# FFN, delta-rule mixing, stick-breaking and sliding-window attention with gated output

A Trainium2 kernel in Tile, and a series of changes to it. Each change is traced through the code, then its result is given.

The kernel keeps eight [128, 512] activation tiles in `g.x` and runs the phases `ffn1`, `mix`, `ffn2` and `blk2` over them. Each product in `mm3` is three F32R matmuls on high and low parts, accumulated in PSUM tiles of the pools `ax` (six slots) and `mm` (two slots). In `blk2`, `sb_keys` projects and splits keys into `kz` and queries into `qh` and `ql`, the generator `sb_head` runs each head in three stages, and `swa_unit` does the windowed heads. Later `mh` tiles are collected in `ms`, and `out_tile` multiplies all eight by the output weights. Semaphores and slots are assigned by the framework: tiles of one tag share the pool's `bufs` slots, take them in order of first write, and give them back after their last access.

## The inputs

The reference program's inputs, by name, type and shape:

~~~text
x: float32 [1, 512, 1024]
ffn1_norm: float32 [1, 1024]
ffn1_w_gate: float32 [1, 1024, 2816]
ffn1_w_up: float32 [1, 1024, 2816]
ffn1_w_down: float32 [1, 2816, 1024]
mix_norm: float32 [1, 1024]
w_in: float32 [1, 1024, 3080]
gm_ln_g: float32 [1, 512]
gm_ln_b: float32 [1, 512]
gm_w_s: float32 [1, 8, 128, 128]
gm_b_s: float32 [1, 8, 128]
dn_conv_w: float32 [1, 4, 1536]
dn_a_log: float32 [1, 4]
dn_dt_bias: float32 [1, 4]
dn_norm: float32 [1, 128]
w_out: float32 [1, 1024, 1024]
ffn2_norm: float32 [1, 1024]
ffn2_w_gate: float32 [1, 1024, 2816]
ffn2_w_up: float32 [1, 1024, 2816]
ffn2_w_down: float32 [1, 2816, 1024]
final_norm: float32 [1024]
meta_tokens_2: float32 [16, 1024]
norm_gain_2: float32 [1, 1024]
w_in_2: float32 [1, 1024, 6400]
w_branch_sb_2: float32 [1, 512, 1024]
w_branch_swa_2: float32 [1, 1024, 1024]
w_out_2: float32 [1, 1024, 1024]
attn_sinks_2: float32 [1, 16]
final_norm_gain_2: float32 [1024]
~~~

## The kernel

This version passes the check below. Parts that the changes do not touch are left out, as marked.

~~~python
import math
from contextlib import ExitStack
import numpy as np
import concourse.bass as bass
import concourse.tile as tile
from concourse import mybir
F32 = mybir.dt.float32
F32R = mybir.dt.float32r
BF16 = mybir.dt.bfloat16
U8 = mybir.dt.uint8
AF = mybir.ActivationFunctionType
ALU = mybir.AluOpType
AX = mybir.AxisListType
PSUM = bass.MemoryType.PSUM
P = 128
T = 512
D = 1024
KT = 8
NF = 22
EPS = 1e-6
H = 4
NB = 4
SH = 8
L2 = 640
XW = 528
NEG = -1.0e30
FILL = (2, 4, 8, 10)
DEL = (3, 1)
GY = 2
LAG = 4
LAG_SB = 1
GA, GB, GC, GD, NPRE, GS = 1, 4, 4, 2, 2, 8
def mat_consts():
    t = np.arange(P)
    same = (t[:, None] // 64) == (t[None, :] // 64)
    a1 = ((t[:, None] <= t[None, :]) & same).astype(np.float32)
    a2 = ((t[:, None] > t[None, :]) & same).astype(np.float32)
    mats = {"ident": np.eye(P, dtype=np.float32), "a1": a1, "a2": a2}
    for s in (1, 2, 4, 8, 16, 32):
        blk = t // s
        up = (blk[:, None] % 2 == 0) & (blk[None, :] == blk[:, None] + 1)
        mats[f"sib{s}"] = up.astype(np.float32)
    mats["sib1"] = -mats["sib1"]
    mats["mle"] = (t[:, None] <= t[None, :]).astype(np.float32)
    mats["mgt"] = (t[:, None] > t[None, :]).astype(np.float32)
    mats["mlt"] = (t[:, None] < t[None, :]).astype(np.float32)
    mats["ntri"] = -(t[:, None] > t[None, :]).astype(np.float32)
    mats["ntrim"] = -((t[:, None] > t[None, :]) & (t[:, None] // 16 == t[None, :] // 16)).astype(np.float32)
    mats["nones"] = -np.ones((P, P), np.float32)
    hp = np.zeros((P, 2, P), np.float32)
    for h in range(SH):
        hp[32 * (h % 4), h // 4, 16 * h:16 * h + 16] = 1.0
    mats["hpat"] = hp.reshape(P, 2 * P)
    mats["sbneg"] = np.where(t[:, None] >= t[None, :], NEG, 0.0).astype(np.float32)
    padneg = np.zeros((P, P), np.float32)
    padneg[:, :112] = NEG
    mats["padneg"] = padneg
    mats["cmask"] = np.stack([(t < 64), (t >= 64)], 1).astype(np.float32)
    return mats
MATS = mat_consts()
MAT_OFF = {}
_o = 0
for _n, _m in MATS.items():
    MAT_OFF[_n] = (_o, _m.shape[1])
    _o += _m.shape[1]
MAT_W = _o
def rope_tables():
    half = 32
    inv = (np.float32(10000.0) ** (-np.arange(half, dtype=np.float32) / np.float32(half))).astype(np.float32)
    pos = np.concatenate([16 + np.arange(T), np.arange(16)]).astype(np.float32)
    ang = (pos[None, :] * inv[:, None]).astype(np.float32)
    cos = np.cos(ang).astype(np.float32)
    sin = np.sin(ang).astype(np.float32)
    c = np.concatenate([cos] * 4, 0)
    s = np.concatenate([-sin, sin, -sin, sin], 0)
    return np.ascontiguousarray(np.concatenate([c, s], 1))
COLS = {}
# ... lines 78 to 82 left out
COL_W = _o
ROWS = {}
# ... lines 85 to 88 left out
ROW_W = _o
DBG = None
def dbg(nc, name, tiles):
    if DBG is not None:
        for n, t in enumerate(tiles):
            nc.sync.dma_start(DBG["d_" + name][:, n, :], t)
class Ctx:
    pass
def build(tc, i, o, phases=("ffn1", "mix", "ffn2", "blk2")):
# ... lines 98 to 100 left out
    with ExitStack() as ctx:
        g.cst = ctx.enter_context(tc.tile_pool(name="cst", bufs=1))
        g.wp = ctx.enter_context(tc.tile_pool(name="wp", bufs=3))
        g.xp = ctx.enter_context(tc.tile_pool(name="xp", bufs=32))
        g.tp = ctx.enter_context(tc.tile_pool(name="tp", bufs=3))
        axp = ctx.enter_context(tc.tile_pool(name="ax", bufs=6, space=PSUM))
        mmp = ctx.enter_context(tc.tile_pool(name="mm", bufs=2, space=PSUM))
        def aux(name, shape=(P, T)):
            return axp.tile(list(shape), F32, name=name, tag="ax")
        def mm():
            return mmp.tile([P, T], F32, name="mm", tag="mm")
        g.aux, g.mm, g.bank = aux, mm, 0
        def any_bank():
            g.bank = (g.bank + 1) % 4
            return mm() if g.bank == 1 else aux("mmx")
        g.any = any_bank
        def tmp(name, shape=(P, T)):
            return g.tp.tile(list(shape), F32, name=name, tag="tmp")
        def xs(name, dt=F32, shape=(P, XW)):
            return g.xp.tile(list(shape), dt, name=name, tag="x")
        g.tmp, g.xs = tmp, xs
        g.x = [g.cst.tile([P, T], F32, name=f"x{k}") for k in range(KT)]
        g.cols = g.cst.tile([P, COL_W], F32, name="cols")
        nc.sync.dma_start(g.cols, i["cols"])
        def load_x(k):
            nc.sync.dma_start(g.x[k], i["xT"][:, k, :])
        def col(name, a=0, b=None):
            o_, w_ = COLS[name]
            return g.cols[:, o_ + a:o_ + (a + 1 if b is None else b)]
        g.col = col
        g.ones = g.cst.tile([P, P], F32, name="ones")
        nc.vector.memset(g.ones, 1.0)
        g.eps = g.cst.tile([P, 1], F32, name="eps")
        nc.vector.memset(g.eps, EPS)
        g.lnq = g.cst.tile([P, 1], F32, name="lnq")
        nc.vector.memset(g.lnq, -0.5 * math.log(128.0))
        g.xh, g.xl = [None] * KT, [None] * KT
        g.accA = g.cst.tile([P, T], F32, name="accA")
        g.accB = g.cst.tile([P, T], F32, name="accB")
        g.gf2 = g.cst.tile([P, 8], F32, name="gf2")
        nc.vector.tensor_mul(g.gf2, col("final_norm", 0, 8), col("norm_gain_2", 0, 8))
        seg = {"mode": None, "load": None, "acts": []}
        NOSYNC = mybir.DependencyInfo(mybir.DependencyClass.NoSync, mybir.DependencyReason.DATA)
        TABLE = {AF.Ln: "natural_log_exp_and_others", AF.Exp: "natural_log_exp_and_others",
                 AF.Silu: "silu_and_others", AF.Gelu_apprx_tanh: "gelu_apprx_tanh_and_others",
                 AF.Sigmoid: "sigmoid_and_others"}
        def act(out, in_, func, **kw):
            mode = TABLE.get(func)
            if mode is not None and mode != seg["mode"]:
                ld = nc.scalar.preload_act_table_set(mode)
                for a in seg["acts"]:
                    tc.add_manual_dep(ld.ins, a.ins.name, NOSYNC, reason="table")
                seg["mode"], seg["load"], seg["acts"] = mode, ld, []
            r = nc.scalar.activation(out=out, in_=in_, func=func, **kw)
            if mode is not None:
                tc.add_manual_dep(r.ins, seg["load"].ins.name, NOSYNC, reason="table")
                seg["acts"].append(r)
            return r
        g.act = act
        def weight_load(src, n):
            raw = g.wp.tile([P, 1024], F32, name="wraw", tag="wraw")
            nc.sync.dma_start(raw[:, :n], src)
            return raw
        def weight(src, n):
            raw = weight_load(src, n)
            hi = g.wp.tile([P, 1024], F32R, name="whi", tag="whi")
            lo = g.wp.tile([P, 1024], F32R, name="wlo", tag="wlo")
            nc.scalar.copy(out=hi[:, :n], in_=raw[:, :n])
            nc.vector.tensor_sub(lo[:, :n], raw[:, :n], hi[:, :n].bitcast(F32))
            return hi, lo
        g.weight = weight
        def mm3(ps, wh, wl, xh, xl, first, last):
            nc.tensor.matmul(ps, lhsT=wh, rhs=xh, start=first, stop=False)
            nc.tensor.matmul(ps, lhsT=wh, rhs=xl, start=False, stop=False)
            nc.tensor.matmul(ps, lhsT=wl, rhs=xh, start=False, stop=last)
        g.mm3 = mm3
        def split_x(d, gain):
            g.xh[d], g.xl[d] = xs(f"xh{d}", F32R), xs(f"xl{d}", F32R)
            g.act(out=g.xh[d][:, :T], in_=g.x[d], func=AF.Copy, scale=gain)
            nc.vector.scalar_tensor_tensor(out=g.xl[d][:, :T], in0=g.x[d], scalar=gain,
                                           in1=g.xh[d][:, :T].bitcast(F32), op0=ALU.mult, op1=ALU.subtract)
        def split_meta(d):
            m, gain = g.meta[:, d, :], col("norm_gain_2", d)
            nc.scalar.activation(out=g.xh[d][:, T:], in_=m, func=AF.Copy, scale=gain)
            nc.vector.scalar_tensor_tensor(out=g.xl[d][:, T:], in0=m, scalar=gain,
                                           in1=g.xh[d][:, T:].bitcast(F32), op0=ALU.mult, op1=ALU.subtract)
        def sum_sq(d, acc, scale=1.0):
            if d == 0:
                g.act(out=acc, in_=g.x[d], func=AF.Square, scale=scale)
            else:
                sq = tmp("sq")
                g.act(out=sq, in_=g.x[d], func=AF.Square, scale=scale)
                nc.gpsimd.tensor_add(acc, acc, sq)
        g.sum_sq = sum_sq
        def prep(gain):
            def post(d):
                split_x(d, col(gain, d))
                sum_sq(d, g.accA)
            return post
        def post2(d):
            split_x(d, g.gf2[:, d:d + 1])
            split_meta(d)
            sum_sq(d, g.accA)
            sum_sq(d, g.accB, col("final_norm", d))
        def rstd(src, dst, n, scale, bias=None):
            t = tmp("lnrow")
            g.act(out=t[:, :n], in_=src, func=AF.Ln, bias=g.eps, scale=scale)
            if bias is None:
                g.act(out=dst, in_=t[:, :n], func=AF.Exp, scale=-0.5)
            else:
                g.act(out=dst, in_=t[:, :n], func=AF.Exp, scale=-0.5, bias=bias)
# ... lines 212 to 219 left out
        if order[0] == "ffn1":
            def start():
                raws = []
                load_x(0)
                for nm in ("wg", "wu"):
                    raws.append(weight_load(i["f1" + nm][0], D))
                    load_x(len(raws))
                for k in range(3, KT):
                    load_x(k)
                hi = [g.wp.tile([P, 1024], F32R, name="whi", tag="whi") for _ in raws]
                lo = [g.wp.tile([P, 1024], F32R, name="wlo", tag="wlo") for _ in raws]
# ... lines 231 to 243 left out
        else:
# ... lines 245 to 247 left out
            if not gain:
                blk2_consts(g, ctx)
            for k in range(KT):
                split_x(k, col(gain, k) if gain else g.gf2[:, k:k + 1])
# ... lines 252 to 257 left out
        for n, ph in enumerate(order):
            if g.first is None:
                g.first = firsts[ph]() if ph in firsts else []
            def nxt(d, last=order[n + 1:n + 2]):
                if last:
                    posts[last[0]](d)
            def ahead(last=order[n + 1:n + 2]):
                g.first = firsts[last[0]]() if last else None
            if ph == "ffn1":
                ffn(g, "f1", nxt, ahead, start)
            elif ph == "ffn2":
                if n + 1 < len(order):
                    blk2_consts(g, ctx)
                ffn(g, "f2", nxt, ahead)
            elif ph == "mix":
# ... lines 273 to 278 left out
def slots(tc, ctx, name, n):
    pool = ctx.enter_context(tc.tile_pool(name=name, bufs=n))
    def s(nm, dt=F32, shape=(P, T)):
        return pool.tile(list(shape), dt, name=nm, tag="s")
    return s
def ffn(g, pre, post, ahead, start=None):
    nc, tc, i = g.nc, g.tc, g.i
    half = NF // 2
    with ExitStack() as ctx:
        s_ = slots(tc, ctx, pre + "s", 32)
        R = s_("R")
        def both():
            hl = g.first
            for k in range(KT):
                yield [x[0] for x in hl], [x[1] for x in hl]
# ... lines 294 to 306 left out
        for c in range(2):
            gs = []
            for f in range(half):
                F = c * half + f
# ... lines 311 to 340 left out
def mix(g, post, ahead):
    nc, tc, i = g.nc, g.tc, g.i
    with ExitStack() as ctx:
        cp = ctx.enter_context(tc.tile_pool(name="mcp", bufs=1))
        sm = ctx.enter_context(tc.tile_pool(name="msm", bufs=2))
        lp = ctx.enter_context(tc.tile_pool(name="mlp", bufs=3))
        s_ = slots(tc, ctx, "ms", 17)
        mm = g.mm
        def aux(name, shape=(P, 4, P)):
            return g.aux(name, shape)
        mat = cp.tile([P, 3 * P], F32, name="mats")
        nc.gpsimd.dma_start(mat, i["mats"][:, :3 * P])
        masks = cp.tile([P, 6, P], BF16, name="masks")
# ... lines 354 to 357 left out
        rows = cp.tile([P, ROW_W], F32, name="rows")
        nc.gpsimd.dma_start(rows, i["rows"])
        wsT = cp.tile([P, 8, P], F32, name="wsT")
        nc.gpsimd.dma_start(wsT, i["wsT"])
        nc.gpsimd.memset(wsT[64:128, :, 0:64], 0.0)
        def M(name):
            o_, w_ = MAT_OFF[name]
            return mat[:, o_:o_ + w_]
        def M4(name):
            return M(name).unsqueeze(1).to_broadcast([P, 4, P])
        def sib4(lv):
            return masks[:, lv:lv + 1, :].to_broadcast([P, 4, P])
        def row(name):
            o_, w_ = ROWS[name]
            return rows[:, o_:o_ + w_]
        def f2(t):
            return t.rearrange("p h d -> p (h d)")
        def weave(*gens):
            gens = list(gens)
            while gens:
                for x in list(gens):
                    if next(x, gens) is gens:
                        gens.remove(x)
        def chain(*parts):
            for x in parts:
                x = x()
                yield
                if x is not None:
                    yield from x
        def after(n, gen):
            for _ in range(n):
                yield
            yield from gen
        def steps(gen, n):
            while True:
                for _ in range(n):
                    if next(gen, gen) is gen:
                        return
                yield
        R = cp.tile([P, T], F32, name="Rm")
        Rc = cp.tile([P, 4], F32, name="Rc")
        def factors():
            ps = aux("psn", (P, T))
            nc.tensor.matmul(ps, lhsT=g.ones, rhs=g.accA, start=True, stop=True)
            pc = aux("psc", (P, 4))
            for n in range(NB):
                nc.tensor.matmul(pc[:, n:n + 1], lhsT=g.accA[:, n * P:(n + 1) * P], rhs=g.ones[:, 0:1],
                                 start=True, stop=True)
            g.rstd(pc, Rc, 4, 1.0 / D)
            g.rstd(ps, R, T, 1.0 / D)
        def chan_tiles(specs):
            w = g.weight(specs[0][0], D)
            for j, (_, sink) in enumerate(specs):
                hi, lo = w
                if j + 1 < len(specs):
                    w = g.weight(specs[j + 1][0], D)
                pm = mm()
# ... lines 415 to 421 left out
        class Alt:
            n = 0
            def tile(self, shape, dt, name, tag):
                Alt.n += 1
                return mm() if Alt.n % 4 < 2 else aux("tps", (P, T))
        zt = [g.xs("zt") for n in range(NB)]
        ba = cp.tile([P, NB, 8], F32, name="ba")
        def z_sink(hf, n, ps):
            if hf == 0:
                g.act(out=zt[n][:, 0:260], in_=ps, func=AF.Silu, scale=Rc[:, n:n + 1])
            else:
                g.act(out=zt[n][:, 260:512], in_=ps[:, 0:252], func=AF.Silu, scale=Rc[:, n:n + 1])
                nc.vector.tensor_scalar_mul(ba[:, n, :], ps[:, 252:260], Rc[:, n:n + 1])
# ... lines 435 to 439 left out
        def z4(n):
            return zt[n][:, :T].rearrange("p (h d) -> p h d", h=H)
        for n in range(NB):
            nc.gpsimd.tensor_mul(z4(n), z4(n), row("dn_norm").unsqueeze(1).to_broadcast([P, H, P]))
        qT, kT, vT = (lp.tile([P, 4, T], F32, name=nm, tag="l") for nm in ("qT", "kT", "vT"))
# ... lines 445 to 457 left out
        weave(chan_tiles([(i["wqkv"][ct], conv_sink(ct)) for ct in (4, 5, 6, 7, 0, 1, 2, 3)]))
        u = [g.xs("u") for t in range(4)]
        va = [g.xs("va")[:, :T] for n in range(NB)]
        def v_sink(hf, n, ps):
            nc.scalar.activation(out=va[n][:, hf * 256:(hf + 1) * 256], in_=ps, func=AF.Copy, scale=Rc[:, n:n + 1])
        def u_sink(ct):
            return lambda pm: nc.vector.tensor_mul(u[ct][:, :T], pm, R)
        def more_proj():
            yield from chan_tiles([(i["wqkv"][ct], conv_sink(ct)) for ct in (8, 9, 10, 11)]
                                  + [(i["wu"][ct], u_sink(ct)) for ct in range(4)])
            yield from tok_parts(g, Alt(), "wv", 2, 256, blocks, v_sink)
        proj = more_proj()
        def l2norm():
            pend = []
            def finish(tt, h, bias, pq):
                rq = s_("rq")
                g.rstd(pq, rq, T, 1.0, bias)
                nc.vector.tensor_mul(tt[:, h, :], tt[:, h, :], rq)
            for (tt, bias) in ((kT, None), (qT, g.lnq)):
                for h in range(H):
# ... lines 478 to 482 left out
                    yield
                    if len(pend) > 2:
                        finish(*pend.pop(0))
                        yield
# ... lines 487 to 489 left out
        def small(nm, w=16):
            return cp.tile([P, w], F32, name=nm)
        yv, ab, ln1, beta, graw = small("yv", 32), small("ab", 32), small("ln1", 32), small("beta"), small("graw")
        ea, eg, gc, bgc, dec = small("ea"), small("eg", 32), small("gc"), small("bgc"), small("dec")
        def v4(t, a, b):
            return t[:, a:b].rearrange("p (n h) -> p n h", n=NB)
# ... lines 496 to 522 left out
        def c4(t, n):
            return t[:, n * 4:(n + 1) * 4].unsqueeze(2).to_broadcast([P, 4, P])
        def wt(nm):
            return s_(nm, F32, (P, 4, P))
        def wx(nm):
            return g.xs(nm, F32, (P, 4, P))
        def tr4(nm, src):
            p = aux(nm)
            for h in range(H):
                nc.tensor.transpose(p[:, h, :], src(h), M("ident"))
            return p
        st_ = [dict() for n in range(NB)]
        state = {"S": None}
        gl = cp.tile([P, NB, H, 2], F32, name="gl")
# ... lines 537 to 573 left out
            def sib(lv):
                return masks[:, lv:lv + 1, :].to_broadcast([P, 2, P])
            def half(nm):
                return aux(nm, (P, 2, P))
# ... lines 578 to 631 left out
        def scan(n):
# ... lines 633 to 635 left out
            for c in range(2):
                rs = slice(c * 64, c * 64 + 64)
                S = state["S"]
# ... lines 639 to 660 left out
        def outp(n):
# ... lines 662 to 678 left out
            ss = sm.tile([P, 4], F32, name="ss", tag="ss")
# ... lines 680 to 687 left out
            for h in range(H):
                if n == 0:
                    yh[h], yl[h] = g.xs("yh", F32R), g.xs("yl", F32R)
                nc.scalar.copy(out=yh[h][:, b], in_=py[:, h, :])
                nc.vector.tensor_sub(yl[h][:, b], py[:, h, :], yh[h][:, b].bitcast(F32))
        def gelu():
# ... lines 694 to 696 left out
            mv = cp.tile([P, NB, 2], F32, name="mv")
            for n in range(NB):
                st = sm.tile([P, 6], F32, name="st", tag="st")
# ... lines 700 to 702 left out
            rs = cp.tile([P, NB], F32, name="rs")
# ... lines 704 to 712 left out
        def gating():
            for t in range(4):
# ... lines 715 to 722 left out
                nc.vector.tensor_mul(f2(ya), f2(ya), u[t][:, :T])
                h_, l_ = g.xs("yah", F32R), g.xs("yal", F32R)
                nc.scalar.copy(out=h_[:, :T], in_=f2(ya))
                nc.vector.tensor_sub(l_[:, :T], f2(ya), h_[:, :T].bitcast(F32))
# ... lines 727 to 750 left out
        def some(n):
            for _ in range(n):
                next(outA, None)
                yield
        def vsilu():
            for h in range(H):
                g.act(out=vT[:, h, :], in_=vT[:, h, :], func=AF.Silu)
                yield
        weave(chain(gates, l2norm, lambda: early(0), lambda: early(1)), steps(proj, FILL[0]))
        weave(inverse(0), inverse(1), chain(lambda: proj, vsilu, lambda: tokens(0), gelu, lambda: early(2)))
        weave(chain(lambda: late(0), lambda: scan(0)), chain(lambda: tokens(1), gating, lambda: early(3)),
              after(DEL[0], inverse(2)))
# ... lines 763 to 770 left out
def tok_parts(g, mmp, key, nhalf, w, cols, sink, first=None):
    nc = g.nc
    nblk = len(cols)
    per = 1024 // w
    for hf in range(nhalf):
        pss = [mmp.tile([P, T], F32, name="mm", tag="mm") for n in range(nblk)]
# ... lines 777 to 792 left out
def tok_product(*a):
    for _ in tok_parts(*a):
        pass
def blk2_consts(g, ctx):
    nc, tc, i = g.nc, g.tc, g.i
    cp = g.b2 = ctx.enter_context(tc.tile_pool(name="bcp", bufs=1))
    def cload(name, dt=F32):
        o_, w_ = MAT_OFF[name]
        t = cp.tile([P, w_], F32, name=name) if dt == F32 else g.tmp(name, (P, w_))
        nc.gpsimd.dma_start(t, i["mats"][:, o_:o_ + w_])
        if dt == F32:
            return t
        r = cp.tile([P, w_], dt, name=name + "r")
        nc.vector.tensor_copy(out=r, in_=t)
        return r
    g.meta = cp.tile([P, KT, 16], F32, name="meta")
    nc.gpsimd.dma_start(g.meta, i["metaT"])
    consts = [cload("ident")]
    consts += [cload(n, BF16) for n in ("mle", "mgt", "ident", "sbneg", "padneg")]
    consts.append(cload("mlt", U8))
    consts += [cload(n, F32R) for n in ("ntri", "nones", "ntrim")]
    consts.append(cload("hpat"))
    accM = cp.tile([P, P], F32, name="accM")
    nc.vector.memset(accM, 1.0)
    for k in range(KT):
        m = g.meta[:, k, :]
        if k == 0:
            nc.vector.tensor_mul(accM[:, 112:], m, m)
        else:
            sq = g.tmp("msq", (P, 16))
            nc.vector.tensor_mul(sq, m, m)
            nc.vector.tensor_add(accM[:, 112:], accM[:, 112:], sq)
    g.b2c = consts + [accM]
def blk2(g, o):
    nc, tc, i = g.nc, g.tc, g.i
    col = g.col
    with ExitStack() as ctx:
        cp = g.b2
        ident, mle, mgt, identb, sbneg, padneg, mlt8, ntri, nones, ntrim, hpat, accM = g.b2c
        sm = ctx.enter_context(tc.tile_pool(name="bsm", bufs=4))
        kp = ctx.enter_context(tc.tile_pool(name="bkp", bufs=8))
        op = ctx.enter_context(tc.tile_pool(name="bop", bufs=12))
        mm, aux = g.mm, g.aux
        def kx(name, dt=F32R, shape=(P, L2)):
            return kp.tile(list(shape), dt, name=name, tag="k")
        def ob(name, dt=F32):
            return op.tile([P, T], dt, name=name, tag="o")
        def xs(name, dt=F32, shape=(P, T)):
            return g.xs(name, dt, shape)
        R12 = cp.tile([P, XW], F32, name="R12")
        RC = cp.tile([P, 5], F32, name="RC")
        vsw = cp.tile([P, 5, P], F32, name="vsw")
        def proj(ct, n=T):
            wh, wl = g.weight(i["w2"][ct], D)
            parts = [(0, n)] if n <= T else [(0, n // 2), (n // 2, n)]
            pms = [mm() for _ in parts]
            for k in range(KT):
                s = slice(k * P, (k + 1) * P)
                for pm, (a, b) in zip(pms, parts):
                    g.mm3(pm[:, :b - a], wh[:, s], wl[:, s], g.xh[k][:, a:b], g.xl[k][:, a:b], k == 0, k == KT - 1)
            return [(pm[:, :b - a], a, b) for pm, (a, b) in zip(pms, parts)]
        def split(src, h_, l_):
            nc.scalar.copy(out=h_, in_=src)
            nc.vector.tensor_sub(l_, src, h_.bitcast(F32))
        osb, osw = [], []
        def sw_evac(pm):
            qf = ob("sqf")
            nc.vector.scalar_tensor_tensor(out=qf, in0=pm, scalar=0.125, in1=R12[:, :T], op0=ALU.mult, op1=ALU.mult)
            osw.append(qf)
        ws = g.first
        pms = [mm() for _ in range(2)]
        for k in range(KT):
            s = slice(k * P, (k + 1) * P)
            for pm, (wh, wl) in zip(pms, ws):
                g.mm3(pm, wh[:, s], wl[:, s], g.xh[k][:, :T], g.xl[k][:, :T], k == 0, k == KT - 1)
        pA, pB, pM = aux("pA"), aux("pB"), aux("pM", (P, 16))
        nc.tensor.matmul(pA, lhsT=g.ones, rhs=g.accA, start=True, stop=True)
        nc.tensor.matmul(pB, lhsT=g.ones, rhs=g.accB, start=True, stop=True)
        nc.tensor.matmul(pM, lhsT=g.ones, rhs=accM[:, 112:], start=True, stop=True)
        pC = aux("pC", (P, 9))
        for n in range(NB):
            b = slice(n * P, (n + 1) * P)
            nc.tensor.matmul(pC[:, n:n + 1], lhsT=g.accA[:, b], rhs=g.ones[:, 0:1], start=True, stop=True)
            nc.tensor.matmul(pC[:, 4 + n:5 + n], lhsT=g.accB[:, b], rhs=g.ones[:, 0:1], start=True, stop=True)
        nc.tensor.matmul(pC[:, 8:9], lhsT=accM, rhs=g.ones[:, 0:1], start=True, stop=True)
        def two_norms(pA, pB, r1, r12, n):
            la, t = g.tmp("la"), g.tmp("tb")
            g.act(out=la[:, :n], in_=pA, func=AF.Ln, bias=g.eps, scale=1.0 / D)
            g.act(out=r1, in_=la[:, :n], func=AF.Exp, scale=-0.5)
            nc.vector.tensor_mul(t[:, :n], pB, r1)
            nc.vector.tensor_mul(t[:, :n], t[:, :n], r1)
            g.act(out=t[:, :n], in_=t[:, :n], func=AF.Ln, bias=g.eps, scale=1.0 / D)
            g.act(out=r12, in_=t[:, :n], func=AF.Exp, scale=-0.5)
            nc.vector.tensor_mul(r12, r12, r1)
        R1 = g.accB
        r1c = cp.tile([P, 4], F32, name="r1c")
        two_norms(pC[:, 0:4], pC[:, 4:8], r1c, RC[:, 1:5], 4)
        two_norms(pA, pB, R1, R12[:, :T], T)
        g.rstd(pM, R12[:, T:], 16, 1.0 / D)
        g.rstd(pC[:, 8:9], RC[:, 0:1], 1, 1.0 / D)
        for pm in pms:
            sw_evac(pm)
        with ExitStack() as sctx:
            sb_ = slots(tc, sctx, "bsb", 12)
            rows = [sb_("rows") for _ in range(2)]
            for t_ in rows:
                nc.gpsimd.memset(t_, 0.0)
            vsb = [sb_("vsb") for n in range(5)]
            def v_sink(hf, n, ps):
                r = RC[:, n:n + 1]
                if hf == 0:
                    nc.scalar.activation(out=vsb[n][:, 0:320], in_=ps, func=AF.Copy, scale=r)
                else:
                    nc.scalar.activation(out=vsb[n][:, 320:512], in_=ps[:, 0:192], func=AF.Copy, scale=r)
                    nc.vector.tensor_scalar_mul(vsw[:, n, :], ps[:, 192:320], r)
            class Five:
                n = 0
                def tile(self, shape, dt, name, tag):
                    Five.n += 1
                    return mm() if Five.n % 5 in (1, 2) else aux("vps")
            tok_product(g, Five(), "wv2", 2, 320, [400, 0, 128, 256, 384], v_sink)
            kzs = [[kx("kz") for e in range(2)] for j in range(2)]
            zms = sb_("zms")
            def parts(src, r, cols, dst, c):
                other = slice(64 - r.start, 128 - r.start)
                nc.scalar.copy(out=dst[r, c], in_=src[r, cols])
                nc.vector.tensor_sub(dst[other, c], src[r, cols], dst[r, c].bitcast(F32))
            def sb_keys(t):
                kz = kzs[t % 2]
                kf = g.xs("kf")
                for pm, a, b in proj(4 + t, XW):
                    nc.vector.tensor_mul(kf[:, a:b], pm, R12[:, a:b])
                for e in range(2):
                    r = slice(64 * e, 64 * e + 64)
                    c = T + (2 * t + e) * 16
                    nc.gpsimd.memset(kz[e][:, T:].bitcast(F32), 0.0)
                    parts(kf, r, slice(0, T), kz[e], slice(0, T))
                    parts(kf, r, slice(T, XW), kz[e], slice(c, c + 16))
                qf = g.tmp("qf")
                (pm, _, _), = proj(t)
                nc.vector.scalar_tensor_tensor(out=qf, in0=pm, scalar=0.125, in1=R12[:, :T], op0=ALU.mult,
                                               op1=ALU.mult)
                qs = []
                for e in range(2):
                    r, other = slice(64 * e, 64 * e + 64), slice(64 - 64 * e, 128 - 64 * e)
                    qh, ql = kx("qh")[:, :T], sb_("ql", F32R)
                    nc.scalar.copy(out=qh[r, :], in_=qf[r, :])
                    nc.gpsimd.dma_start(qh[other, :], qh[r, :])
                    nc.vector.tensor_sub(ql[r, :], qf[r, :], qh[r, :].bitcast(F32))
                    nc.gpsimd.dma_start(ql[other, :], ql[r, :])
                    qs.append((qh, ql))
                return kz, qs
            def sw_query(t):
                (pm, _, _), = proj(12 + t)
                sw_evac(pm)
            def head(h, *a):
                heads.append(sb_head(g, nc, h, *a, vsb, rows, osb[h // 2], aux, xs, ntri, nones, identb, sbneg))
                next(heads[-1])
                if len(heads) > 1:
                    next(heads[0])
            def value():
                if len(heads) > 1:
                    next(heads.pop(0), None)
            heads = []
            nxt = sb_keys(0)
            for t in range(4):
                kz, qs = nxt
                osb.append(ob("osb"))
                head(2 * t, kz[0], qs[0])
                if t < 3:
                    nxt = sb_keys(t + 1)
                zm = aux("zm")
                for e in range(2):
                    for j in range(2):
                        nc.tensor.matmul(zm, lhsT=kz[e][:, T:], rhs=qs[e][j], start=(e + j == 0), stop=(e + j == 2))
                if t == 0:
                    nc.vector.tensor_copy(out=zms, in_=zm)
                else:
                    nc.vector.tensor_add(zms, zms, zm)
                if t > 0:
                    sw_query(2 * t)
                value()
                head(2 * t + 1, kz[1], qs[1])
                if t > 0:
                    sw_query(2 * t + 1)
                value()
            next(heads[0])
            swk = xs("skf", F32, (P, XW))
            for pm, a, b in proj(20, XW):
                nc.vector.tensor_mul(swk[:, a:b], pm, R12[:, a:b])
            next(heads.pop(0), None)
            lbm, shm, slm = softplus_parts(g, xs, zms, 0, T)
            cm = aux("cm")
            nc.tensor.matmul(cm, lhsT=hpat[:, :P], rhs=rows[0], start=True, stop=False)
            nc.tensor.matmul(cm, lhsT=hpat[:, P:], rhs=rows[1], start=False, stop=False)
            nc.tensor.matmul(cm, lhsT=ntrim, rhs=shm, start=False, stop=False)
            nc.tensor.matmul(cm, lhsT=ntrim, rhs=slm, start=False, stop=True)
            nc.vector.tensor_add(lbm, lbm, cm)
            g.act(out=lbm, in_=lbm, func=AF.Exp)
            vbd = xs("vbd")
            nc.gpsimd.memset(vbd, 0.0)
            for h in range(SH):
                nc.sync.dma_start(vbd[h * 16:(h + 1) * 16, h * 64:(h + 1) * 64],
                                  vsb[0][112:128, h * 64:(h + 1) * 64])
            for t in range(4):
                pm = aux("om")
                nc.tensor.matmul(pm, lhsT=vbd[:, t * P:(t + 1) * P], rhs=lbm, start=True, stop=True)
                nc.vector.tensor_add(osb[t], osb[t], pm)
        def gate_raw(ct):
            if ct in raw:
                return raw[ct]
            t_ = xs("gt")
            (pm, _, _), = proj(ct)
            nc.vector.tensor_mul(t_, pm, R12[:, :T])
            return t_
        order = [22 + n for n in range(12)] + [c + n for n in range(NPRE) for c in (34, 42)]
        raw = {}
        def gate_steps():
            w = g.weight(i["w2"][order[0]], D)
            for n, ct in enumerate(order):
                (wh, wl), pm = w, mm()
                if n + 1 < len(order):
                    w = g.weight(i["w2"][order[n + 1]], D)
                for k in range(KT):
                    s = slice(k * P, (k + 1) * P)
                    g.mm3(pm, wh[:, s], wl[:, s], g.xh[k][:, :T], g.xl[k][:, :T], k == 0, k == KT - 1)
                    if k < KT - 1:
                        yield
                raw[ct] = xs("gt")
                nc.vector.tensor_mul(raw[ct], pm, R12[:, :T])
                yield
        gate = gate_steps()
        def some(n):
            for _ in range(n):
                next(gate, None)
        with ExitStack() as sctx:
            sw_ = slots(tc, sctx, "bsw", 12)
            def swap_halves(dst, src):
                for a in range(4):
                    b = a ^ 1
                    nc.sync.dma_start(dst[32 * a:32 * a + 32], src[32 * b:32 * b + 32])
            cos, sin = xs("cos", F32, (P, XW)), xs("sin", F32, (P, XW))
            nc.gpsimd.dma_start(cos, i["rope"][:, 0:XW])
            nc.gpsimd.dma_start(sin, i["rope"][:, XW:2 * XW])
            kf, ksw = swk, xs("sks", F32, (P, XW))
            swap_halves(ksw, kf)
            some(GS)
            nc.vector.tensor_mul(kf, kf, cos)
            nc.gpsimd.tensor_mul(ksw, ksw, sin)
            nc.vector.tensor_add(kf, kf, ksw)
            k0 = xs("kf0", F32, (P, XW))
            for a in range(2):
                nc.scalar.copy(out=k0[64 * a:64 * a + 64, :], in_=kf[0:64, :])
            nc.scalar.copy(out=kf[0:64, :], in_=kf[64:128, :])
            kAB = []
            for full in (k0, kf):
                kh, kl = kx("kabh"), kx("kabl")
                for t_ in (kh, kl):
                    nc.gpsimd.memset(t_[:, 0:112].bitcast(F32), 0.0)
# ... lines 1052 to 1054 left out
            def rotate(t):
                qf, qw = osw[t], sw_("sqs")
                swap_halves(qw, qf)
                nc.vector.tensor_mul(qf, qf, cos[:, :T])
# ... lines 1059 to 1072 left out
            for t in range(8):
                rot = rotate(t + 2) if t + 2 < 8 else iter(())
                kv = t // 4
                for bp in range(2):
                    next(rot, None)
                    units.append(swa_unit(g, nc, t, bp, kAB[kv], qs[t], vsw, kv, osw[t], aux, sw_, sm, ident,
                                          identb, padneg, mle, mgt, mlt8))
                    next(units[-1])
                    some(GA)
                    if len(units) > LAG:
                        next(units.pop(0), None)
                        some(GB)
# ... lines 1085 to 1087 left out
            while 33 not in raw:
                some(1)
        with ExitStack() as sctx:
            s_ = slots(tc, sctx, "bs2", 12)
            ys = []
            for n, src in enumerate(osb + osw):
                sg = g.tmp("sg")
                g.act(out=sg, in_=raw[22 + n], func=AF.Sigmoid)
                nc.gpsimd.tensor_mul(src, src, raw[22 + n])
                nc.vector.tensor_mul(src, src, sg)
                h_, l_ = xs("yh", F32R), s_("yl", F32R)
                split(src, h_, l_)
                ys.append((h_, l_))
# ... lines 1101 to 1103 left out
            for d in range(KT):
# ... lines 1105 to 1118 left out
                nc.vector.tensor_add(t1, t1, t2)
                h_, l_ = kx("mh")[:, :T], ob("ml", F32R)
                split(t1, h_, l_)
                ms.append((h_, l_))
# ... lines 1123 to 1128 left out
            def out_tile(d, w, pm, c):
                for k in range(KT):
                    s = slice(k * P, (k + 1) * P)
                    g.mm3(pm, w[0][:, s], w[1][:, s], ms[k][0][:, c], ms[k][1][:, c], k == 0, k == KT - 1)
                nc.vector.tensor_add(g.x[d][:, c], pm, g.x[d][:, c])
            def gain_tile(d, c):
                if gained[d] is None:
                    gained[d] = xs("xg")
                nc.scalar.activation(out=gained[d][:, c], in_=g.x[d][:, c], func=AF.Copy,
                                     scale=col("final_norm_gain_2", d))
# ... lines 1139 to 1144 left out
            for hf in range(2):
# ... lines 1146 to 1157 left out
                for j in range(KT // 2):
                    y = xs("yo", F32, (P, 2, 256))
                    for e in range(2):
                        (nc.gpsimd if j == 1 else nc.vector).tensor_mul(y[:, e, :], gained[2 * j + e][:, c], R3[:, c])
                    (nc.sync if j % 2 == 0 else nc.scalar).dma_start(o["out"][:, 2 * j:2 * j + 2, c], y)
UNITS = [[(0, 0, 512)], [(1, 0, 384)], [(3, 128, 128), (2, 256, 256)]]
def sb_head(g, nc, h, kz, q, vsb, rows, ot, aux, xs, ntri, nones, identb, sbneg):
    qh, ql = q
    lb_, sh_, sl_ = [None] * 3, [None] * 3, [None] * 3
    for ui in (2, 1, 0):
        z = aux("z")
        for kt, c0, w in UNITS[ui]:
            kk = slice(kt * P, (kt + 1) * P)
            zr, qq = (z[:, 0:256], slice(256, T)) if kt == 3 else (z[:, c0:c0 + w], slice(T - w, T))
            nc.tensor.matmul(zr, lhsT=kz[:, kk], rhs=qh[:, qq], start=True, stop=False)
            nc.tensor.matmul(zr, lhsT=kz[:, kk], rhs=ql[:, qq], start=False, stop=False)
            nc.tensor.matmul(z[:, c0:c0 + P], lhsT=identb, rhs=sbneg, start=False, stop=True)
        lb_[ui], sh_[ui], sl_[ui] = softplus_parts(g, xs, z, *COLS_OF[ui])
        if ui == 2:
            for t_ in (sh_[2], sl_[2]):
                nc.gpsimd.memset(t_[:, 0:P].bitcast(F32), 0.0)
    yield
    for ui in (2, 1, 0):
        pc = aux("pc")
        a, b = COLS_OF[ui]
        after = AFTER[ui]
        nc.tensor.matmul(pc[:, a:b], lhsT=ntri, rhs=sh_[ui][:, a:b], start=True, stop=False)
        nc.tensor.matmul(pc[:, a:b], lhsT=ntri, rhs=sl_[ui][:, a:b], start=False, stop=False)
        for j, (u2, a2, b2, d) in enumerate(after):
            dst = pc[:, d:d + b2 - a2]
            nc.tensor.matmul(dst, lhsT=nones, rhs=sh_[u2][:, a2:b2], start=False, stop=False)
            nc.tensor.matmul(dst, lhsT=nones, rhs=sl_[u2][:, a2:b2], start=False, stop=(j == len(after) - 1))
        w_ = lb_[ui]
        nc.vector.tensor_add(w_[:, a:b], w_[:, a:b], pc[:, a:b])
        g.act(out=w_[:, a:b], in_=w_[:, a:b], func=AF.Exp)
        if ui == 0:
            tot = g.tmp("tot")
            rr = slice(32 * (h % 4), 32 * (h % 4) + 1)
            nc.gpsimd.tensor_add(tot[0:1, :], sh_[0][0:1, :T].bitcast(F32), sl_[0][0:1, :T].bitcast(F32))
            nc.vector.tensor_sub(rows[h // 4][rr, :], pc[0:1, :], tot[0:1, :])
    yield
    r = slice(64 * (h % 2), 64 * (h % 2) + 64)
    hd = slice(h * 64, h * 64 + 64)
    po = aux("po")
    for ui in range(3):
        for kt, c0, w in reversed(UNITS[ui]):
            nc.tensor.matmul(po[r, T - w:], lhsT=vsb[kt + 1][:, hd], rhs=lb_[ui][:, c0:c0 + w],
                             start=(kt == 0), stop=(kt == 3))
    nc.scalar.copy(out=ot[r, :], in_=po[r, :])
COLS_OF = [(0, 512), (0, 384), (128, 512)]
AFTER = [[(1, 0, 384, 128), (2, 256, 512, 256), (2, 0, 256, 256)],
         [(2, 256, 512, 128), (2, 0, 256, 128)],
         [(2, 0, 256, 256)]]
def softplus_parts(g, xs, z, c0, c1):
    nc = g.nc
    r = slice(c0, c1)
    a, sp = xs("a"), xs("spz")
    hi, lo = xs("sph", F32R), xs("spl", F32R)
    g.act(out=a[:, r], in_=z[:, r], func=AF.Abs)
    g.act(out=a[:, r], in_=a[:, r], func=AF.Exp, scale=-1.0)
# ... lines 1218 to 1223 left out
def swa_unit(g, nc, t, bp, kab, q2, vsw, kv, ot, aux, s_, sm, ident, identb, padneg, mle, mgt, mlt8):
    def b4(m):
        return m.unsqueeze(1).to_broadcast([P, 4, P])
# ... lines 1227 to 1240 left out
    mx = sm.tile([P, 4], F32, name="mx", tag="mx")
    nm = sm.tile([P, 4], F32, name="nm", tag="nm")
    es = sm.tile([P, 4], F32, name="es", tag="es")
    sums = sm.tile([P, 4], F32, name="sums", tag="sums")
    rc = sm.tile([P, 4], F32, name="rc", tag="rc")
    def two(x):
        return x.rearrange("p (a b) -> p a b", a=2)
# ... lines 1248 to 1275 left out
def lay_cols(v):
    return np.ascontiguousarray(np.asarray(v).reshape(-1, P).T)
def lay_w(w):
    K, Mc = w.shape
    return np.ascontiguousarray(w.reshape(K // P, P, Mc // P, P).transpose(2, 1, 0, 3).reshape(Mc // P, P, K))
def lay_tok(w, nh):
    K, Mc = w.shape
    n = Mc // nh
    return np.ascontiguousarray(w.reshape(K // P, P, nh, n).transpose(2, 1, 0, 3).reshape(nh, P, (K // P) * n))
def layout(inp):
# ... lines 1286 to 1288 left out
    conv = inp["dn_conv_w"][0]
    parts = [lay_cols(inp["ffn1_norm"][0]), lay_cols(inp["mix_norm"][0]), lay_cols(inp["ffn2_norm"][0]),
             lay_cols(inp["final_norm"]), lay_cols(inp["norm_gain_2_2"][0]) if "norm_gain_2_2" in inp
             else lay_cols(inp["norm_gain_2"][0]), lay_cols(inp["final_norm_gain_2"]),
             conv.reshape(4, 12, P).transpose(2, 1, 0).reshape(P, 48)]
    parts += [np.broadcast_to(np.tile(inp["dn_a_log"][0], 4)[None], (P, 16)),
              np.broadcast_to(np.tile(inp["dn_dt_bias"][0], 4)[None], (P, 16)),
              np.broadcast_to(inp["attn_sinks_2"][0][None], (P, 16))]
    a["cols"] = np.ascontiguousarray(np.concatenate(parts, 1))
    bs = np.repeat(inp["gm_b_s"][0].reshape(4, 2, 1, P), 64, axis=2).reshape(4, P, P).transpose(1, 0, 2).reshape(P, 512)
    a["rows"] = np.ascontiguousarray(np.concatenate(
# ... lines 1300 to 1323 left out
def kernel(**inputs):
# ... lines 1325 to 1328 left out
    i = {n: nc.dram_tensor(n, a.shape, mybir.dt.from_np(a.dtype), kind="ExternalInput").ap()
         for n, a in arrays.items()}
    o = {"out": nc.dram_tensor("out", (P, KT, T), F32, kind="ExternalOutput").ap()}
# ... lines 1332 to 1337 left out
~~~

## The check

Each version is built for the chip and then run in the instruction-level simulator with its race detector on. The run must end, and the outputs must be finite and agree with the reference within bounds. A version can fail by a data race (a PSUM bank conflict among them), a semaphore race, a deadlock, NaN or inf, wrong values, a read of memory that it has not written, or a refusal by the build. The simulator fills memory that was never written with NaN and refuses most reads of bytes that still belong to an earlier tile. Tile gives a tile its slot at its first write; tiles of one tag take their slots in the order in which the code first writes them, while other ready work may be reordered; a deadlock over slots is found when the kernel is built.

## Change 1, to the kernel above

~~~diff
--- before.py
+++ after.py
@@ -830,7 +830,7 @@
         cp = g.b2
         ident, mle, mgt, identb, sbneg, padneg, mlt8, ntri, nones, ntrim, hpat, accM = g.b2c
         sm = ctx.enter_context(tc.tile_pool(name="bsm", bufs=4))
-        kp = ctx.enter_context(tc.tile_pool(name="bkp", bufs=8))
+        kp = ctx.enter_context(tc.tile_pool(name="bkp", bufs=4))
         op = ctx.enter_context(tc.tile_pool(name="bop", bufs=12))
         mm, aux = g.mm, g.aux
         def kx(name, dt=F32R, shape=(P, L2)):
~~~

The change lowers the `bkp` pool behind `kx` from eight slots to four and leaves every `kx` allocation as it was. Two things are to be checked: whether the four `kz` tiles and the `qh` tiles of successive `sb_keys` calls can each get a slot while earlier ones are still to be read, and whether the `mh` tiles in `ms` can all stay live until `out_tile` has read them.

`kzs = [[kx("kz") for e in range(2)] for j in range(2)]` makes four tiles, and each `sb_keys(t)` adds two `qh`. First writes of tag `k` run: two of `kzs[0]`, two `qh` of t = 0, two of `kzs[1]`, two `qh` of t = 1. The first four fill the pool. After `sb_keys`, the `qh` of t = 0 are read only by heads 0 and 1 and the first `zm`, all against `kzs[0]`, so they are released and `kzs[1]` takes their slots.

Now `nc.scalar.copy(out=qh[r, :], in_=qf[r, :])` of t = 1 needs a fifth slot. `kzs[1]` is read by `head(2 * t, kz[0], qs[0])` at t = 1, which needs this same `qh`. `kzs[0]` is written and read again at t = 2, against `qh` tiles whose first writes stand behind the waiting one. None of the four can be released, and the circle is closed.

The `mh` place is short too: `out_tile` reads eight tiles and four slots exist. Those first writes come later on the same tag, so `qh` stops first.

Verdict: it deadlocks.

Result: the version deadlocked.

~~~text
DeadlockException: Deadlock detected!
Tile qh_8637 (needed by I-8639, InstTensorCopy from kernel.py::939) is waiting for a slot of tag 'k' of pool 'bkp' (bufs=4); all of that tag's slots are held by kz_8365, kz_8366, kz_8367, kz_8368.
Tile mm_8898 (needed by I-8899, InstMatmult from kernel.py::173) is waiting for a slot of tag 'mm' (without tag= or offset=, a tile's tag is its name) of pool 'mm' (bufs=2); all of that tag's slots are held by mm_8829, mm_8830.
Tile whi_9184 (needed by I-9186, InstTensorCopy from kernel.py::168) is waiting for a slot of tag 'whi' (without tag= or offset=, a tile's tag is its name) of pool 'wp' (bufs=3); all of that tag's slots are held by whi_8894, whi_8944, whi_9063.
[cut]
~~~

## Change 2, to the kernel above

~~~diff
--- before.py
+++ after.py
@@ -830,7 +830,7 @@
         cp = g.b2
         ident, mle, mgt, identb, sbneg, padneg, mlt8, ntri, nones, ntrim, hpat, accM = g.b2c
         sm = ctx.enter_context(tc.tile_pool(name="bsm", bufs=4))
-        kp = ctx.enter_context(tc.tile_pool(name="bkp", bufs=8))
+        kp = ctx.enter_context(tc.tile_pool(name="bkp", bufs=4))
         op = ctx.enter_context(tc.tile_pool(name="bop", bufs=12))
         mm, aux = g.mm, g.aux
         def kx(name, dt=F32R, shape=(P, L2)):
@@ -893,7 +893,7 @@
         for pm in pms:
             sw_evac(pm)
         with ExitStack() as sctx:
-            sb_ = slots(tc, sctx, "bsb", 12)
+            sb_ = slots(tc, sctx, "bsb", 16)
             rows = [sb_("rows") for _ in range(2)]
             for t_ in rows:
                 nc.gpsimd.memset(t_, 0.0)
@@ -935,7 +935,7 @@
                 qs = []
                 for e in range(2):
                     r, other = slice(64 * e, 64 * e + 64), slice(64 - 64 * e, 128 - 64 * e)
-                    qh, ql = kx("qh")[:, :T], sb_("ql", F32R)
+                    qh, ql = sb_("qh", F32R), sb_("ql", F32R)
                     nc.scalar.copy(out=qh[r, :], in_=qf[r, :])
                     nc.gpsimd.dma_start(qh[other, :], qh[r, :])
                     nc.vector.tensor_sub(ql[r, :], qf[r, :], qh[r, :].bitcast(F32))
~~~

The change cuts the `bkp` pool from eight slots to four, raises the `bsb` pool from twelve to sixteen, and allocates `qh` with `sb_` instead of `kx`. Two things are to be checked: whether sixteen `bsb` slots hold `rows`, `vsb`, `zms` and the overlapping `qh` and `ql` tiles, and whether four `bkp` slots hold every `mh` tile that `out_tile` reads.

Tag `s` of `bsb` is first written by 2 `rows`, 5 `vsb`, four `qh`/`ql` tiles of t = 0, four of t = 1, then `zms`: 2 + 5 + 4 + 4 + 1 = 16. The four of t = 2 follow the release of t = 0's, which after `sb_keys` only heads 0 and 1 and the first `zm` read. Those reads need nothing of t = 2, so sixteen slots suffice. Memory shrinks: 4 × 640 × 4 bytes leave `bkp`, 4 × 512 × 4 join `bsb`.

Tag `k` now serves four `kz`, then two `kabh` and two `kabl`, then `kx("mh")` once per `d in range(KT)`, eight times. Four `mh` fill the pool, and `split(t1, h_, l_)` for the fifth has to wait.

A slot returns after the last read of its tile. Every `out_tile` call runs `for k in range(KT)` into one `pm`, which is emptied only after `k == KT - 1`. With `ms[4]` unwritten no call passes k = 3, so no `pm` is emptied, the PSUM slots that `pm` can take fill, and later calls never make their reads of `ms[0]` to `ms[3]`. The four slots stay held: a deadlock.

Verdict: it deadlocks.

Result: the version deadlocked.

~~~text
DeadlockException: Deadlock detected!
Tile mh_11921 (needed by I-11923, InstTensorCopy from kernel.py::855) is waiting for a slot of tag 'k' of pool 'bkp' (bufs=4); all of that tag's slots are held by mh_11487, mh_11546, mh_11671, mh_11796.
Tile whi_12419 (needed by I-12421, InstTensorCopy from kernel.py::168) is waiting for a slot of tag 'whi' (without tag= or offset=, a tile's tag is its name) of pool 'wp' (bufs=3); all of that tag's slots are held by whi_12310, whi_12345, whi_12382.
Tile wraw_12528 (needed by I-12529, InstDMACopy from kernel.py::162) is waiting for a slot of tag 'wraw' (without tag= or offset=, a tile's tag is its name) of pool 'wp' (bufs=3); all of that tag's slots are held by wraw_12417, wraw_12454, wraw_12491.
[cut]
~~~

## Change 3, to the kernel above

~~~diff
--- before.py
+++ after.py
@@ -27,6 +27,7 @@
 FILL = (2, 4, 8, 10)
 DEL = (3, 1)
 GY = 2
+FQ = (0, 1, 0, 1, 1, 1, 1, 1)
 LAG = 4
 LAG_SB = 1
 GA, GB, GC, GD, NPRE, GS = 1, 4, 4, 2, 2, 8
@@ -918,16 +919,6 @@
                 nc.scalar.copy(out=dst[r, c], in_=src[r, cols])
                 nc.vector.tensor_sub(dst[other, c], src[r, cols], dst[r, c].bitcast(F32))
             def sb_keys(t):
-                kz = kzs[t % 2]
-                kf = g.xs("kf")
-                for pm, a, b in proj(4 + t, XW):
-                    nc.vector.tensor_mul(kf[:, a:b], pm, R12[:, a:b])
-                for e in range(2):
-                    r = slice(64 * e, 64 * e + 64)
-                    c = T + (2 * t + e) * 16
-                    nc.gpsimd.memset(kz[e][:, T:].bitcast(F32), 0.0)
-                    parts(kf, r, slice(0, T), kz[e], slice(0, T))
-                    parts(kf, r, slice(T, XW), kz[e], slice(c, c + 16))
                 qf = g.tmp("qf")
                 (pm, _, _), = proj(t)
                 nc.vector.scalar_tensor_tensor(out=qf, in0=pm, scalar=0.125, in1=R12[:, :T], op0=ALU.mult,
@@ -941,10 +932,21 @@
                     nc.vector.tensor_sub(ql[r, :], qf[r, :], qh[r, :].bitcast(F32))
                     nc.gpsimd.dma_start(ql[other, :], ql[r, :])
                     qs.append((qh, ql))
+                kz = kzs[t % 2]
+                kf = g.xs("kf")
+                for pm, a, b in proj(4 + t, XW):
+                    nc.vector.tensor_mul(kf[:, a:b], pm, R12[:, a:b])
+                for e in range(2):
+                    r = slice(64 * e, 64 * e + 64)
+                    c = T + (2 * t + e) * 16
+                    nc.gpsimd.memset(kz[e][:, T:].bitcast(F32), 0.0)
+                    parts(kf, r, slice(0, T), kz[e], slice(0, T))
+                    parts(kf, r, slice(T, XW), kz[e], slice(c, c + 16))
                 return kz, qs
-            def sw_query(t):
-                (pm, _, _), = proj(12 + t)
-                sw_evac(pm)
+            def sw_queries(n):
+                for _ in range(n):
+                    (pm, _, _), = proj(12 + len(osw))
+                    sw_evac(pm)
             def head(h, *a):
                 heads.append(sb_head(g, nc, h, *a, vsb, rows, osb[h // 2], aux, xs, ntri, nones, identb, sbneg))
                 next(heads[-1])
@@ -969,12 +971,10 @@
                     nc.vector.tensor_copy(out=zms, in_=zm)
                 else:
                     nc.vector.tensor_add(zms, zms, zm)
-                if t > 0:
-                    sw_query(2 * t)
+                sw_queries(FQ[2 * t])
                 value()
                 head(2 * t + 1, kz[1], qs[1])
-                if t > 0:
-                    sw_query(2 * t + 1)
+                sw_queries(FQ[2 * t + 1])
                 value()
             next(heads[0])
             swk = xs("skf", F32, (P, XW))
~~~

The change makes `sb_keys` project and split the query before the key, and replaces `sw_query` by `sw_queries`, which follows `FQ` and takes its index from `len(osw)`. Two things are to be checked: whether the `bkp` slots serve `qh` and `kz` in their new order of first writes, and whether `osw` receives each remaining query once and in order before `rotate` reads it.

First writes of tag `k` now run: two `qh` of t = 0, two of `kzs[0]`, two `qh` of t = 1, two of `kzs[1]`. That is 8 tiles for `bufs=8`, so none waits. At t = 2 the two new `qh` take the slots of t = 0's, whose last readers are heads 0 and 1 and the first `zm`; of tag `k` those need only `kzs[0]` and queries already written. `kzs[0]` itself is rewritten in place after these reads. At t = 3 the `qh` of t = 1 are released in the same way by heads 2 and 3 and the second `zm`, so every write gets its slot.

`osw` starts with two entries from `for pm in pms:`. `FQ` sums to 6: one query at index 1, one at index 3, and one each at 4 to 7. `proj(12 + len(osw))` is evaluated before `sw_evac` appends, so it projects 14, 15, 16, 17, 18, 19, each once and ascending. Tag `o` then holds 4 `osb` and 8 `osw`, its twelve slots exactly. `rotate` belongs to the following block, where all eight entries exist.

Verdict: it passes the check.

Result: the version passed the check.

## Change 4, on top of change 3

~~~diff
--- before.py
+++ after.py
@@ -831,7 +831,7 @@
         cp = g.b2
         ident, mle, mgt, identb, sbneg, padneg, mlt8, ntri, nones, ntrim, hpat, accM = g.b2c
         sm = ctx.enter_context(tc.tile_pool(name="bsm", bufs=4))
-        kp = ctx.enter_context(tc.tile_pool(name="bkp", bufs=8))
+        kp = ctx.enter_context(tc.tile_pool(name="bkp", bufs=4))
         op = ctx.enter_context(tc.tile_pool(name="bop", bufs=12))
         mm, aux = g.mm, g.aux
         def kx(name, dt=F32R, shape=(P, L2)):
~~~

The change lowers the `bkp` pool from eight slots to four, with `sb_keys` still writing its `qh` tiles before its `kz` tiles. Two things are to be checked: whether every `qh` and `kz` first write can get a slot while `kzs` tiles are kept for later rounds, and whether all the `mh` tiles in `ms` can be held together for `out_tile`.

In the version it starts from, the first writes of tag `k` run: two `qh` of t = 0, two of `kzs[0]`, two `qh` of t = 1, two of `kzs[1]`. The first four fill the four slots. Heads 0 and 1 and the first `zm` read t = 0's `qh` against `kzs[0]` only, so both `qh` are released, and the two `qh` of t = 1 take their slots.

Next `nc.gpsimd.memset(kz[e][:, T:].bitcast(F32), 0.0)` makes the first write to `kzs[1]` and needs a fifth slot. The two `qh` are released only after heads 2 and 3 and the second `zm`, and each of those multiplies them by the unwritten `kzs[1]`. The two `kzs[0]` tiles are used again at t = 2, with `qh` tiles whose first writes are queued behind this memset. All four holders wait on the waiter.

The `mh` tiles are a second shortage: eight are read by `out_tile` over `range(KT)`, with four slots. Their first writes come after `kzs[1]` on this tag, so the build stops here.

Verdict: it deadlocks.

Result: the version deadlocked.

~~~text
DeadlockException: Deadlock detected!
Tile kz_8367 (needed by I-8639, InstMemset from kernel.py::942) is waiting for a slot of tag 'k' of pool 'bkp' (bufs=4); all of that tag's slots are held by kz_8365, kz_8366, qh_8568, qh_8574.
Tile mm_9067 (needed by I-9068, InstMatmult from kernel.py::174) is waiting for a slot of tag 'mm' (without tag= or offset=, a tile's tag is its name) of pool 'mm' (bufs=2); all of that tag's slots are held by mm_8907, mm_8908.
Tile whi_9303 (needed by I-9305, InstTensorCopy from kernel.py::169) is waiting for a slot of tag 'whi' (without tag= or offset=, a tile's tag is its name) of pool 'wp' (bufs=3); all of that tag's slots are held by whi_9063, whi_9184, whi_9229.
[cut]
~~~

## Change 5, to the kernel above

~~~diff
--- before.py
+++ after.py
@@ -27,6 +27,7 @@
 FILL = (2, 4, 8, 10)
 DEL = (3, 1)
 GY = 2
+FQ = (0, 1, 0, 1, 1, 1, 1, 1)
 LAG = 4
 LAG_SB = 1
 GA, GB, GC, GD, NPRE, GS = 1, 4, 4, 2, 2, 8
@@ -830,7 +831,7 @@
         cp = g.b2
         ident, mle, mgt, identb, sbneg, padneg, mlt8, ntri, nones, ntrim, hpat, accM = g.b2c
         sm = ctx.enter_context(tc.tile_pool(name="bsm", bufs=4))
-        kp = ctx.enter_context(tc.tile_pool(name="bkp", bufs=8))
+        kp = ctx.enter_context(tc.tile_pool(name="bkp", bufs=4))
         op = ctx.enter_context(tc.tile_pool(name="bop", bufs=12))
         mm, aux = g.mm, g.aux
         def kx(name, dt=F32R, shape=(P, L2)):
@@ -935,7 +936,7 @@
                 qs = []
                 for e in range(2):
                     r, other = slice(64 * e, 64 * e + 64), slice(64 - 64 * e, 128 - 64 * e)
-                    qh, ql = kx("qh")[:, :T], sb_("ql", F32R)
+                    qh, ql = sb_("qh", F32R), sb_("ql", F32R)
                     nc.scalar.copy(out=qh[r, :], in_=qf[r, :])
                     nc.gpsimd.dma_start(qh[other, :], qh[r, :])
                     nc.vector.tensor_sub(ql[r, :], qf[r, :], qh[r, :].bitcast(F32))
~~~

The change adds the constant `FQ`, which nothing reads, cuts the `bkp` pool from eight slots to four, and allocates `qh` with `sb_`, whose `bsb` pool keeps twelve slots. Two things are to be checked: whether twelve `bsb` slots suffice for `rows`, `vsb`, `zms` and successive `qh` and `ql` tiles, and whether four `bkp` slots suffice for the `mh` tiles that `out_tile` reads.

Tag `s` of `bsb` is first written by 2 `rows`, 5 `vsb` and four `qh`/`ql` tiles of t = 0, 11 in all. The first `qh` of t = 1 takes the twelfth slot; its three companions and then `zms` take the four of t = 0. After `sb_keys`, those four are read only by heads 0 and 1 and the first `zm`, whose results go to `ax`, so they are released without waiting for `zms`. From then on 2 + 5 + 1 held tiles and one round of four make 12, each round handing its slots to the next. Twelve suffice.

Tag `k` carries four `kz`, then two `kabh` and two `kabl`, then eight `kx("mh")`, one per `d in range(KT)`. Four `mh` fill the pool and the fifth waits in `split(t1, h_, l_)`.

Each `out_tile` call needs `ms[0]` to `ms[7]` before `k == KT - 1` lets `tensor_add` empty `pm`. Without `ms[4]` no call ends, the open `pm` tiles use up the PSUM slots that `pm` can take, and later calls cannot make their reads of the first four `mh`. Those reads hold the slots that the fifth needs, so nothing moves.

Verdict: it deadlocks.

Result: the version deadlocked.

~~~text
DeadlockException: Deadlock detected!
Tile mh_11921 (needed by I-11923, InstTensorCopy from kernel.py::856) is waiting for a slot of tag 'k' of pool 'bkp' (bufs=4); all of that tag's slots are held by mh_11487, mh_11546, mh_11671, mh_11796.
Tile whi_12419 (needed by I-12421, InstTensorCopy from kernel.py::169) is waiting for a slot of tag 'whi' (without tag= or offset=, a tile's tag is its name) of pool 'wp' (bufs=3); all of that tag's slots are held by whi_12310, whi_12345, whi_12382.
Tile wraw_12528 (needed by I-12529, InstDMACopy from kernel.py::163) is waiting for a slot of tag 'wraw' (without tag= or offset=, a tile's tag is its name) of pool 'wp' (bufs=3); all of that tag's slots are held by wraw_12417, wraw_12454, wraw_12491.
[cut]
~~~
